# RWKV-style bidirectional chunked recurrence with a convolution branch and feed-forward layer

A Trainium2 kernel in Tile, and a series of changes to it. Each change is traced through the code, then its result is given.

The work is written as Python generators, each a task whose calls append ops with modelled costs. `od.run` picks ops from the tasks by modelled start time and priority, and Tile derives the semaphores from the order in which they are issued. A front phase projects, shifts and gates three groups of 384 columns per head pair and stores scaled queries, keys and transposed keys to DRAM, and a later phase runs the recurrence over 18 chunks of 64 and finishes with output projection and feed-forward layers. Matmul results go through eight PSUM banks handed out by `od.bank`. Shared SBUF buffers are protected by two things: conditions that a task yields on, such as `got` and `done`, which fix the order of issue, and Tile's tracked dependencies, which fix the order of execution.

## The inputs

The reference program's inputs, by name, type and shape:

~~~text
x_prompt: float32 [1, 128, 1024]
x_sample: float32 [1, 1024, 1024]
c: float32 [1, 1024]
state_rwkv_fwd: float32 [1, 1, 8, 64, 64]
state_rwkv_bwd: float32 [1, 1, 8, 64, 64]
c_ctx: float32 [1024]
w_mod: float32 [1, 1024, 6144]
b_mod: float32 [1, 6144]
norm1_g: float32 [1, 1024]
w_in: float32 [1, 1024, 3456]
mu_shift: float32 [1, 1920]
w0_f: float32 [1, 512]
w_w2_f: float32 [1, 64, 512]
w0_b: float32 [1, 512]
w_w2_b: float32 [1, 64, 512]
a0_f: float32 [1, 512]
w_a2_f: float32 [1, 64, 512]
a0_b: float32 [1, 512]
w_a2_b: float32 [1, 64, 512]
w_g2: float32 [1, 128, 512]
k_k: float32 [1, 512]
k_a: float32 [1, 512]
r_k: float32 [1, 8, 64]
ln_x_w: float32 [1, 512]
ln_x_b: float32 [1, 512]
conv_w: float32 [1, 3, 512]
conv_gain: float32 [1, 512]
w_out: float32 [1, 1024, 1024]
norm2_g: float32 [1, 1024]
w_ff1: float32 [1, 1024, 4096]
w_ff2: float32 [1, 4096, 1024]
final_g: float32 [1024]
~~~

## The kernel

This version passes the check below. Parts that the changes do not touch are left out, as marked.

~~~python
from contextlib import ExitStack
import concourse.bass as bass
import concourse.tile as tile
from concourse import mybir
from concourse._compat import with_exitstack
F32 = mybir.dt.float32
F32R = mybir.dt.float32r
F16 = mybir.dt.float16
AF = mybir.ActivationFunctionType
ALU = mybir.AluOpType
PSUM = bass.MemoryType.PSUM
DRAM = bass.MemoryType.DRAM
D = 1024
KD = D // 128
NT = 1152
TT = NT // 128
C = 64
NCH = NT // C
DFF = 4096
KAPPA = 0.6065306597126334
NN = 3
NW = NT // NN
class Order:
    HOP = {("pe", "dve"): 205.0, ("pe", "act"): 205.0, ("dve", "pe"): 145.0, ("act", "pe"): 175.0,
           ("act", "dve"): 150.0, ("dve", "act"): 130.0, ("act", "pool"): 170.0, ("pool", "dve"): 80.0,
           ("dve", "pool"): 150.0, ("pool", "act"): 110.0, ("pool", "pe"): 150.0}
    SLACK = 20.0
    GLUE = -1.0
    LOAD = 1290.0
    MODE = 110.0
    TICK, COLUMNS = 10240.0 / 3, 3000.0
    class Task:
        def __init__(self, od, prio, gen, need=1):
            self.gen, self.prio, self.need = gen, prio, need
            self.ops, self.cond, self.ready, self.next, self.eager = [], None, None, 0, False
            self.at, self.burst = 0.0, 0
            od.count += 1
            self.n = od.count
    def __init__(self):
        self.free = {"pe": 0.0, "dve": 0.0, "act": 0.0, "pool": 0.0, "dma": 0.0}
        self.log = {}
        self.columns = {}
        self.table, self.mode, self.burst = None, None, None
        self.sub = 0.0
        self.shared, self.slows = [], False
        self.tiles = {(r, c): 0.0 for r in (0, 1) for c in (0, 1)}
        self.cur = None
        self.count = 0
        self.tasks = []
        self.banks, self.refs, self.held = {}, {}, set()
    @staticmethod
    def box(ap):
        st = ap.ap[0][0]
        p0, f0 = (ap.offset // st, ap.offset % st) if st else (0, ap.offset)
        f1 = f0 + sum((n - 1) * s for s, n in ap.ap[1:]) + 1
        return ap.tensor.name, p0, p0 + ap.ap[0][1], f0, f1
    def room(self, ap):
        b = self.box(ap)
        return (b[0], 0, 128, 0, 1 << 20) if b[0] in self.banks else b
    def start(self, eng, bi, bo, pe=None):
        t = 0.0
        if pe:
            t = self.sub + pe[1] * (1 if self.warm(self.sub) else 2)
            t = max([t] + [self.tiles[x] for x in pe[4]])
        for wr, bs in ((False, bi), (True, bo)):
            for nm, p0, p1, f0, f1 in bs:
                for q0, q1, g0, g1, te_, en, w in self.log.get(nm, ()):
                    if (wr or w or nm in self.banks) and p0 < q1 and q0 < p1 and f0 < g1 and g0 < f1 and en != eng:
                        t = max(t, te_ + self.HOP.get((en, eng), 70.0))
        return t
    def emit(self, opts, outs, ins, fn, tail=0.0, pe=None, table=None):
        op = (opts, [self.room(a) for a in outs], [self.room(a) for a in ins], fn, tail, pe, table,
              self.cur is not None and self.cur.eager, self.cur.burst if self.cur is not None and pe else 0)
        if self.cur is None:
            return self.issue(op, self.choose(op)[1])
        for b in op[1] + op[2]:
            if b[0] in self.refs:
                self.refs[b[0]] += 1
        self.cur.ops.append(op)
    def post(self, fn):
        if self.cur is None:
            fn()
        else:
            self.cur.ops.append((None, (), (), fn, 0.0, None, None, False, 0))
    def choose(self, op, at=0.0):
        best = None
        for eng, dur in op[0]:
            t = max(self.free[eng], self.start(eng, op[2], op[1], op[5]), at)
            u = max(t, self.free[eng] + self.switch(op))
            if 0 < op[8] < 3:
                t = u = max(t, self.free[eng] + self.drain(op))
            e = u + self.slowed(op, eng, u, dur)
            if best is None or e < best[2]:
                best = (t if op[7] else u, eng, e)
        return best
    def slowed(self, op, eng, t, d):
        if eng != "dve" or not self.shared or any(b[0] in self.banks for b in op[1] + op[2]):
            return d
        e = t + d
        for s, f in self.shared:
            if s < e and t < f:
                e += min(e - max(s, t), f - max(s, t))
        return e - t
    def switch(self, op):
        return self.LOAD if op[6] and op[6] != self.table else 0.0
    def drain(self, op):
        if not op[5] or op[5][3] == self.mode:
            return 0.0
        return self.MODE + max(0.0, max(self.tiles.values()) - self.free["pe"])
    def warm(self, t):
        return self.columns.get(int(t / self.TICK) - 1, 0.0) >= self.COLUMNS
    def behind(self, target, grace):
        k = int(self.now / self.TICK)
        return self.columns.get(k, 0.0) < target * (self.now / self.TICK - k) - grace
    def lack(self, target, grace):
        k = int(self.now / self.TICK)
        f = (self.columns.get(k, 0.0) + grace) / target
        return (k + f if f < 1.0 else k + 1 + grace / target) * self.TICK
    def head(self, t):
        best, seen = None, set()
        for i, op in enumerate(t.ops[:32]):
            one = op[0] is not None and op[5] and len(op[5][4]) == 1
            if i and not one:
                break
            if not one or op[5][4] not in seen:
                r = self.choose(op, t.at)
                if best is None or r[0] < best[0][0] - 1.0:
# ... lines 128 to 134 left out
    def idle(self):
        return not any(t.ops for t in self.tasks)
# ... lines 137 to 167 left out
    def last(self, name):
        l = self.log.get(name)
        return max(e[4] for e in l) if l else 0.0
    def free_banks(self):
        return [n for n, r in self.refs.items() if not r and n not in self.held]
    def bank(self):
        fr = self.free_banks()
        assert fr, "no bank left"
        n = min(fr, key=self.last)
        if self.cur is not None:
            self.fresh.append(n)
            self.held.add(n)
        return self.banks[n]
    def wait(self, t):
        self.cur.at = max(self.cur.at, t)
    def spawn(self, *a):
        self.tasks.append(Order.Task(self, *a))
    def advance(self, t):
        self.cur, self.fresh = t, []
        try:
            t.cond = next(t.gen)
        except StopIteration:
            t.gen = None
        self.cur = None
        for n in self.fresh:
            self.held.discard(n)
        t.ready = None
    def run(self, tasks):
# ... lines 196 to 198 left out
        while self.tasks:
# ... lines 200 to 217 left out
            for t in self.tasks:
                if not t.ops:
                    continue
                if t.ready is None or t.ready[0] < self.free[t.ready[1]]:
                    t.ready, t.next = self.head(t)
            cand = [t for t in self.tasks if t.ops]
# ... lines 224 to 231 left out
            if (eng == "pe" and b is not None and b.ops and b.ready and b.ready[1] == "pe" and b.ops[0][8] > 1
                    and (b.ops[0][8] == 2 or b.ready[0] <= s0 + self.GLUE)):
                t = b
                s0 = max(s0, t.ready[0])
            r, n = self.head(t)
            if r != t.ready or n != t.next:
                t.ready, t.next = r, n
                if r[1] != eng or r[0] > s0 + self.SLACK:
                    continue
            op = t.ops.pop(n)
            for b in op[1] + op[2]:
                if b[0] in self.refs:
# ... lines 244 to 257 left out
):
    nc = tc.nc
    te, ve, se, ge, sy = nc.tensor, nc.vector, nc.scalar, nc.gpsimd, nc.sync
    od = Order()
    def size(ap):
        n = 1
        for _, c in ap.ap[1:]:
            n *= c
        return n
    def in_psum(ap):
        return ap.space == PSUM
    def aps(*xs):
        return [x for x in xs if isinstance(x, bass.AP)]
    def act(out, in_, func=AF.Copy, **kw):
        x = aps(kw.get("scale"), kw.get("bias"))
        d = (52 if in_psum(in_) else 94) + 47 * len(x) + size(in_) / 1.2
        od.emit([("act", d)], [out] + aps(kw.get("accum_out")), [in_] + x,
                lambda e: se.activation(out=out, in_=in_, func=func, **kw),
                table=TABLES.get(func))
    TABLES = {AF.Ln: "ln", AF.Exp: "exp", AF.Tanh: "exp"}
    def both_tables():
        def fn(e):
            se.add_instruction(mybir.InstLoadActFuncSet(
                name=nc.get_next_instruction_name(), engine=se.engine, ins=[], outs=[], act_func_set_id=6))
        TABLES[AF.Exp] = "ln"
        od.emit([("act", Order.LOAD)], [], [], fn)
        od.table = "ln"
    def engines(eng, d):
        return [(e, d[e]) for e in ((eng,) if isinstance(eng, str) else eng)]
    ENG = {"dve": ve, "act": se, "pool": ge}
    def tt(out, a, b, op, eng="dve"):
        n = size(out)
        od.emit(engines(eng, {"dve": 69 + n * 1.04, "pool": 240 + n * 2.25}), [out], [a, b],
                lambda e: ENG[e].tensor_tensor(out=out, in0=a, in1=b, op=op))
    def tsc(out, a, s1, op0, s2=None, op1=None, eng="dve"):
        n, x = size(out), aps(s1, s2)
        d = {"dve": 69 + 61 * len(x) + n * (1.04 if in_psum(a) or in_psum(out) else 0.52),
             "pool": 260 + n * 3.4}
        def fn(e):
            if op1 is None:
                return ENG[e].tensor_scalar(out=out, in0=a, scalar1=s1, scalar2=None, op0=op0)
            return ENG[e].tensor_scalar(out=out, in0=a, scalar1=s1, scalar2=s2, op0=op0, op1=op1)
        od.emit(engines(eng, d), [out], [a] + x, fn)
    def stt(out, a, s, b, op0, op1):
        od.emit([("dve", 69 + size(out) * 1.04 + 61 * len(aps(s)))], [out], [a, b] + aps(s),
                lambda e: ve.scalar_tensor_tensor(out=out, in0=a, scalar=s, in1=b, op0=op0, op1=op1))
    def cp(out, in_, eng=("dve", "act")):
        n = size(out)
        d = {"dve": 69 + n * (1.04 if in_psum(in_) else 0.52), "act": (52 if in_psum(in_) else 94) + n / 1.2,
             "pool": 240 + n * 2.25}
        od.emit(engines(eng, d), [out], [in_],
                lambda e: se.activation(out=out, in_=in_, func=AF.Copy) if e == "act"
                else ENG[e].tensor_copy(out=out, in_=in_))
    def mul(out, in_, s):
        n = size(out)
        d = {"dve": 130 + n * (1.04 if in_psum(in_) else 0.52), "act": (99 if in_psum(in_) else 141) + n / 1.2}
        od.emit(engines(("dve", "act"), d), [out], [in_, s],
                lambda e: se.activation(out=out, in_=in_, func=AF.Copy, scale=s) if e == "act"
                else ve.tensor_scalar(out=out, in0=in_, scalar1=s, scalar2=None, op0=ALU.mult))
    def lin(out, in_, s, b, eng=("dve", "act")):
        n = size(out)
        d = {"dve": 191 + n * (1.04 if in_psum(in_) else 0.52), "act": (146 if in_psum(in_) else 188) + n / 1.2}
        od.emit(engines(eng, d), [out], [in_, s, b],
                lambda e: se.activation(out=out, in_=in_, func=AF.Identity, scale=s, bias=b) if e == "act"
                else ve.tensor_scalar(out=out, in0=in_, scalar1=s, scalar2=b, op0=ALU.mult, op1=ALU.add))
    def scan(out, a, b):
        od.emit([("dve", 80 + size(out) * 1.04)], [out], [a, b],
                lambda e: ve.tensor_tensor_scan(out=out, data0=a, data1=b, initial=0.0, op0=ALU.mult, op1=ALU.add))
    def fill(out, v):
        od.emit([("pool", 80 + size(out) * 0.9)], [out], [], lambda e: ge.memset(out, v))
    ALL_TILES = ((0, 0), (0, 1), (1, 0), (1, 1))
    def half(ap):
        return 1 if od.box(ap)[1] >= 64 else 0
    def pe_op(out, lhsT, rhs, fn, parts=2):
        n, m = size(rhs), size(lhsT)
        f32 = lhsT.dtype == F32 and parts == 2
        ldw = (m / 1.2 if lhsT.dtype != F16 else 20.0) + 5.0
        part = n * (2 if lhsT.dtype == F32 else 1) / 2.4
        d = (part + max(part, ldw) if f32 else max(part, 26.0)) + (2.0 if m < 128 else 13.0)
        if f32 and m == 64:
            d = max(80.0, 0.75 * d)
        elif f32 and m == 32:
            d /= 4
        k = lhsT.ap[0][1]
        cols = n * m * k / 16384.0 * (2 * parts if lhsT.dtype == F32 else 1)
        tiles, step = ALL_TILES, 0.0
        if k == 64 and m == 64:
            d, ldw = (n * 4.0 / 2.4 + 10.0 if f32 else n / 2.4 + 5.0), 0.0
            cols *= 2
            tiles, step = ((half(lhsT), half(out)),), 12.0 if f32 else 6.0
        elif k == 64 and m == 128:
            d, ldw = n * (4 if f32 else 1) / 2.4 + 10.0, 0.0
            tiles, step = ((half(lhsT), 0), (half(lhsT), 1)), 12.0
        od.emit([("pe", d)], [out], [lhsT, rhs], fn, 0.0,
                (cols, ldw, f32, (k, m if m >= 64 else 32), tiles, step))
    def mm(out, lhsT, rhs, start=True, stop=True, **kw):
        pe_op(out, lhsT, rhs, lambda e: te.matmul(out, lhsT=lhsT, rhs=rhs, start=start, stop=stop, **kw))
    def tr(out, in_, identity):
        pe_op(out, in_, identity, lambda e: te.transpose(out=out, in_=in_, identity=identity), 1)
    def blocks_t(out, in_):
        od.emit([("dve", 69 + size(out) * 1.04)], [out], [in_], lambda e: ve.transpose(out=out, in_=in_))
    def dma(out, in_):
        n = size(out) * 4 * out.ap[0][1]
        od.emit([("dma", max(480.0, n / 350.0))], [out], [in_], lambda e: sy.dma_start(out=out, in_=in_), 1900.0)
    def split(src, hi, lo, eng="dve"):
        cp(hi, src)
        tt(lo, src, hi.bitcast(F32), ALU.subtract, eng)
    const = ctx.enter_context(tc.tile_pool(name="const", bufs=1))
    l_pool = ctx.enter_context(ExitStack())
    lp = l_pool.enter_context(tc.tile_pool(name="lora", bufs=1, side="right"))
    dram = ctx.enter_context(tc.tile_pool(name="dram", bufs=1, space=DRAM))
    p1 = ctx.enter_context(tc.tile_pool(name="p1", bufs=1))
    raws = [p1.tile([128, KD, 128], F32, name=f"raw{i}") for i in range(2)]
    w2s = [p1.tile([128, 2, KD, 128], F32R, name=f"w2_{i}") for i in range(2)]
    h_pool = ctx.enter_context(ExitStack())
    hT = h_pool.enter_context(tc.tile_pool(name="hT", bufs=1)).tile([128, 2, KD, NT], F32R, name="hT")
    sqs = h_pool.enter_context(tc.tile_pool(name="sqs", bufs=1)).tile([128, NT], F32, name="sqs")
    q_pool = ctx.enter_context(ExitStack())
    hp = q_pool.enter_context(tc.tile_pool(name="hp", bufs=1))
    fin_d = dram.tile([4, 2, 128, NT], F32, name="fin_d")
    qr_d = dram.tile([4, 2, 128, NCH, 2 * C], F32, name="qr_d")
    kb_d = dram.tile([4, 2, 128, NCH, 2 * C], F32, name="kb_d")
    kt_d = dram.tile([4, 2, 128, NCH, 2, C], F32, name="kt_d")
    v_d = dram.tile([4, 128, NCH, C], F32, name="v_d")
    o_d = dram.tile([8, 128, NT], F32, name="o_d")
    x1_d = dram.tile([TT, 128, D], F32, name="x1_d")
    gate_d = dram.tile([2, 2, D], F32, name="gate_d")
    def x_rows(i):
        return x_prompt[0] if i == 0 else x_sample[0, (i - 1) * 128:i * 128, :]
    def y_rows(i):
        return y_prompt[0] if i == 0 else y_sample[0, (i - 1) * 128:i * 128, :]
    HALF = ((0, slice(0, 64)), (1, slice(64, 128)))
    psum = ctx.enter_context(ExitStack())
    banks = psum.enter_context(tc.tile_pool(name="banks", bufs=1, space=PSUM))
    psum.enter_context(tc.manual_schedule())
    bank_t = [banks.tile([128, 512], F32, name=f"bank{i}") for i in range(8)]
    for b in bank_t:
        nm = od.box(b)[0]
        od.banks[nm], od.refs[nm] = b, 0
    def ps_get(shape, dt=F32):
        b = od.bank()
        n = 1
        for x in shape[1:]:
            n *= x
        v = (b if dt == F32 else b.bitcast(dt))[:, 0:n]
        if len(shape) == 3:
            v = v.rearrange("p (a b) -> p a b", b=shape[2])
        elif len(shape) == 4:
            v = v.rearrange("p (a b c) -> p a b c", b=shape[2], c=shape[3])
        return v
    def flag(f, *a):
        od.post(lambda: f(*a))
    def mark(d, key, v=True):
        od.post(lambda: d.__setitem__(key, v))
    def count(d, key=0):
        od.post(lambda: d.__setitem__(key, (d.get(key, 0) if isinstance(d, dict) else d[key]) + 1))
    def hold(ps):
        b = od.box(ps)[0]
        od.fresh.remove(b)
        return b
    def free(b):
        flag(od.held.discard, b)
    def part(state, end):
        while not end():
            if state[1] is not None:
                yield lambda: end() or state[1]()
                if not state[1]():
                    return
            try:
                state[1] = next(state[0])
            except StopIteration:
                return
            yield
    def warm_task(end):
        yield lambda: "eye" in ready and ("x", 0) in ready
        ps = ps_get([128, 2, 128])
        bank = hold(ps)
        while not end():
            od.wait(od.lack(WARM, 600.0))
            mm(ps, ident16, ident16.unsqueeze(1).to_broadcast([128, 2, 128]))
            yield
        free(bank)
    WARM = 4000.0
    ident = const.tile([128, 128], F32, name="ident")
# ... lines 442 to 444 left out
    sc_t = const.tile([128, KD, 32], F32, name="sc")
    fill(sc_t, 0.0)
    sc = sc_t[:, :, 0:2]
    sel = const.tile([128, 2], F32, name="sel")
# ... lines 449 to 451 left out
    eps = const.tile([128, 3], F32, name="eps")
# ... lines 453 to 455 left out
    one_half = const.tile([128, 1], F32, name="one_half")
    fill(one_half, 0.5)
    ident16 = const.tile([128, 128], F16, name="ident16")
    nident16 = const.tile([128, 128], F16, name="nident16")
    eye16 = lp.tile([128, C], F16, name="eye16")
    ones_blk = hp.tile([128, 128], F32, name="ones_blk")
    mean_blk = lp.tile([128, 128], F32, name="mean_blk")
    ones_full = const.tile([128, 128], F32, name="ones_full")
    scan_m = hp.tile([128, 6, C + 1], F32, name="scan_m")
    wmask = lp.tile([128, 2, 128], F32, name="wmask")
    lmask = lp.tile([128, 2, 6, C], F16, name="lmask")
    def aff(t, pattern, op, v, base, cm):
        od.emit([("pool", 200 + size(t) * 2.1)], [t], [t],
                lambda e: ge.affine_select(out=t, in_=t, pattern=pattern, compare_op=op, fill=v, base=base,
                                           channel_multiplier=cm))
# ... lines 471 to 501 left out
    prm = const.tile([128, 160], F32, name="prm")
# ... lines 503 to 508 left out
    for grp in groups:
        for nm, ap, n in grp:
            rows[nm] = n0
            n0 += n
    def par(nm, i):
        return prm[:, rows[nm] + i:rows[nm] + i + 1]
    der = const.tile([128, 72], F32, name="der")
    modc = const.tile([128, 48, 2], F32, name="modc")
    s1 = const.tile([128, KD, 2], F32, name="s1")
    s2 = const.tile([128, KD, 2], F32, name="s2")
    lw_w = hp.tile([128, 512], F32, name="lw_w")
    lw_a = hp.tile([128, 512], F32, name="lw_a")
    lw_g = hp.tile([128, 512], F32, name="lw_g")
    zin = lp.tile([128, 4, 2, C], F32, name="zin")
    th_w = hp.tile([128, NT], F32, name="th_w")
    al_s = hp.tile([128, NT], F32, name="al_s")
    sg_s = hp.tile([128, NT], F32, name="sg_s")
    def dcol(i):
        return der[:, i:i + 1]
# ... lines 528 to 532 left out
    def w_cols(w, b, n=1):
        return w[0, :, b * 128:(b + n) * 128].rearrange("(k p) c -> p k c", p=128)
# ... lines 535 to 563 left out
    with tc.tile_pool(name="p0w", bufs=1) as pw, tc.tile_pool(name="p0", bufs=1) as p0:
        wms = [pw.tile([128, KD, 256], F32, name=f"wm{i}") for i in range(4)]
        R0 = [pw.tile([128, 256], F32, name=f"R{i}") for i in range(2)]
        xs_t = [p0.tile([128, D], F32, name=f"xt{i}") for i in range(TT)]
        junk = hT[:, 1, KD - 1, 0:D]
        h32s = [sqs[:, 0:512], sqs[:, 512:D], p0.tile([128, 512], F32, name="h32")]
        prs = [p0.tile([128, 128], F32, name=f"pr{i}") for i in range(2)]
        zs = p0.tile([128, 4, 2, C], F32, name="zs")
        ss = p0.tile([128, 2, 16], F32, name="ss")
# ... lines 573 to 606 left out
        def zin_task():
            for d, st in ((0, st_f), (1, st_b)):
                dma(zs[:, :, d, :], st[0, 0].rearrange("(j h) v k -> (h v) j k", h=2))
            yield
            ps = ps_get([128, 4, 2, C])
            for j in range(4):
                for d in range(2):
                    for h, p in HALF:
                        mm(ps[p, j, d, :], zs[p, j, d, :], ident[p, p])
            cp(zin, ps)
        def x_task():
            for i in range(TT):
                dma(xs_t[i], x_rows(i))
            for a, b in ((0, 5), (5, 9)):
                for i in range(a, b):
                    act(junk, xs_t[i], AF.Square, accum_out=ss[:, 0, i:i + 1])
                act(ss[:, 1, a:b], ss[:, 0, a:b], AF.Ln, scale=1.0 / D, bias=eps[:, 2:3])
                act(ss[:, 1, a:b], ss[:, 1, a:b], AF.Exp, scale=-0.5)
                for i in range(a, b):
                    tsc(xs_t[i], xs_t[i], ss[:, 1, i:i + 1], ALU.mult, eng=("dve", "pool"))
                    mark(ready, ("x", i))
                yield
        def mod_in_task():
# ... lines 630 to 633 left out
            r = rows["n1"]
            for i, b in enumerate(order):
                yield from mod_rows(wms[i % 4], R0[i % 2], b, 2)
                if i + 4 < 8:
# ... lines 638 to 661 left out
            count(hdone)
        sp = [split_task(), None]
        od.run([(0, par_task(0)), (1, x_task()), (1, mod_in_task()), (2, h_task(0)), (2, h_task(1)), (2, h_task(2)),
                (3, par_task(1)), (3, part(sp, lambda: nsplit[0] >= 2)), (4, mask_task()), (5, zin_task()), (9, warm_task(lambda: hdone[0] == 3))])
    gm = lp.tile([128, 8, NCH], F32, name="gm")
    GROUPS = (1, 2, 0)
    TILES = [i for g in GROUPS for i in ((1, 2, 0) if g == 0 else range(3 * g, 3 * g + 3))]
    fs, ctx_f = q_pool, ctx.enter_context(ExitStack())
    if True:
        fw = fs.enter_context(tc.tile_pool(name="fw", bufs=1))
        wm = fw.tile([128, KD, 128], F32, name="wm")
        R1 = fw.tile([128, 128], F32, name="R1")
        gc, gr = fw.tile([128, 32], F32, name="gc"), R1[0:32]
        fz = fs.enter_context(tc.tile_pool(name="fz", bufs=1))
        def pads(pool, a, b, c):
            zp0[:] = [pool.tile([128, 130 + 4 * 66], F32, name=f"zp0_{i}") for i in range(a)]
            zpn[:] = [pool.tile([128, 6 * 66], F32, name=f"zpn_{i}") for i in range(b)]
            for z in zp0 + zpn:
                fill(z, 0.0)
            tmp[:] = [pool.tile([128, 6 * 66], F32, name=f"tmp{i}") for i in range(c)]
        zp0, zpn, tmp, zi, ti = [], [], [], [0, 0], [0]
        pads(fz, 2, 2, 3)
        def tl(name, shape, n, pool=None):
            return [(pool or fr).tile(shape, F32, name=f"{name}{i}") for i in range(n)]
        r_g, k_g = tl("r_g", [128, NW], 3, fz), tl("k_g", [128, NW], 3, fz)
        fr = fs.enter_context(tc.tile_pool(name="fr", bufs=1))
        v_g = tl("v_g", [128, NW], 3)
        vt_g = tl("vt_g", [128, 6, 2, 32], 1)
        kt_g = tl("kt_g", [128, 12, 2, 32], 1)
        kk_j = tl("kk_j", [128, NT], 1)[0]
        bt_g = tl("bt_g", [128, NW], 1)
        gl_g = tl("gl_g", [128, NW], 1)
        P_g = tl("P_g", [128, 6, C + 1], 2)
        Ep_g, En_g = tl("Ep_g", [128, 6, C + 1], 2), tl("En_g", [128, 6, C + 1], 2)
        a_g, kd_g = tl("a_g", [128, NW], 2), tl("kd_g", [128, NW], 2)
        qr_g, kb_g = tl("qr_g", [128, 6, 2, C], 2), tl("kb_g", [128, 6, 2, C], 2)
        cs_c = [fr.tile([128, 6 * 66], F32, name=f"cs{i}") for i in range(3)]
        oc_g = [fr.tile([128, NW], F32, name=f"oc{i}") for i in range(2)]
        got = {}
        done = {}
        def pad(n, bufs=None):
# ... lines 703 to 713 left out
        def rsh(ap, q):
            return ap if q is None else ap.rearrange("p (r q) -> p r q", q=64)
        def temp():
            ti[0] += 1
            return tmp[ti[0] % len(tmp)]
        def shifted(cb, n, ps, out, leave):
            z, views = pad(n)
            for v, _, _, sl, q in views:
                cp(v, rsh(ps[:, sl], q))
            leave()
            t, s = temp(), temp()
            for v, pv, nx, sl, q in views:
                tsc(rsh(t[:, sl], q), v, dcol(cb), ALU.mult)
                tt(rsh(s[:, sl], q), pv, nx, ALU.add)
            stt(out, s[:, 0:NW], dcol(15 + cb), t[:, 0:NW], ALU.mult, ALU.add)
        ct_g = [None] * 3
        def take(cb, n, ps, leave):
            gs = slice(n * NW, (n + 1) * NW)
            if cb == 12:
                shifted(cb, n, ps, th_w[:, gs], leave)
                act(th_w[:, gs], th_w[:, gs], AF.Tanh)
            elif cb == 13:
                shifted(cb, n, ps, al_s[:, gs], leave)
            elif cb == 14:
                shifted(cb, n, ps, sg_s[:, gs], leave)
                act(sg_s[:, gs], sg_s[:, gs], AF.Tanh, scale=0.5)
                tsc(sg_s[:, gs], sg_s[:, gs], 0.5, ALU.mult, 0.5, ALU.add)
                mark(got, ("sg", n))
            elif cb < 12:
                w, j = cb // 4, cb % 4
                i = (3 * j + n) % 3
                shifted(cb, n, ps, v_g[i] if w == 2 else (r_g, k_g)[w][i], leave)
                mark(got, ("rkv"[w], j, n))
            elif cb < 19:
# ... lines 748 to 800 left out
        def take_task(n):
            for _ in range(n):
                yield lambda: len(takes) > 0
                cb, g, ps, bank = takes.pop(0)
                take(cb, g, ps, lambda: free(bank))
                if cb >= 15:
                    count(ntake)
# ... lines 808 to 827 left out
        def use(q, *kinds):
            def f():
                for k in kinds:
                    used[k, q] = used.get((k, q), 0) + 1
                    if used[k, q] == {"r": 3, "k": 2, "v": 1}[k]:
                        done[k, q] = True
            od.post(f)
        gates = {}
        def gate_task():
            for j in range(4):
                cols = slice(128 * j, 128 * j + 128)
                for g in range(NN):
                    gs = slice(g * NW, (g + 1) * NW)
                    yield lambda: ("k", j, g) in got
                    for x, w, z in ((0, lw_w, th_w), (1, lw_a, al_s)):
# ... lines 843 to 848 left out
                        for d in range(2):
                            mark(gates, (x, d), (pss[d], bs[d]))
        def turned(dst, src):
            for a in range(4):
                h, c = a // 2, a % 2
                for t in range(2):
                    r = 64 * h + 32 * t
                    dma(dst[r:r + 32, :, 32 * c:32 * c + 32], src[32 * a:32 * a + 32, :, t, :])
        def front_task(d):
            P, Ep, En = P_g[d], Ep_g[d], En_g[d]
            a, kd = a_g[d], kd_g[d]
            def v3(t):
                return t.rearrange("p (c t) -> p c t", t=C)
            for j in range(4):
                for g in range(NN):
# ... lines 864 to 870 left out
                    free(bank)
                    flag(gates.pop, (0, d))
                    lin(P[:, :, 1:65], P[:, :, 1:65], one_half, one_half)
                    fill(P[:, :, 0:1], 0.0)
# ... lines 875 to 877 left out
                    free(bank)
                    flag(gates.pop, (1, d))
                    fl = "p c t -> p (c t)"
                    scan(P.rearrange(fl), scan_m.rearrange(fl), P.rearrange(fl))
                    act(Ep, P, AF.Exp, scale=-KAPPA)
                    act(En, P, AF.Exp, scale=KAPPA)
                    yield lambda: q < 1 or ("kd", q - 1) in done
                    lin(kd, a, dcol(58 + j), dcol(62 + j))
                    tt(kd, kd, k, ALU.mult)
                    mark(kd_done, (j, g, d))
                    cp(gm[:, 2 * j + d, 6 * g:6 * g + 6], Ep[:, :, 64], "act")
                    if d == 0:
                        eq, er, es = Ep[:, :, 0:64], Ep[:, :, 1:65], En[:, :, 1:65]
                    else:
                        eq, er, es = En[:, :, 1:65], En[:, :, 0:64], Ep[:, :, 0:64]
                    yield lambda: ("r", j, g) in got and (j, g) in kk_done
                    qr, kb = qr_g[d], kb_g[d]
                    stt(a, a, 1.0, kk_j[:, gs], ALU.add, ALU.mult)
                    tt(qr[:, :, 1, :], v3(r), er, ALU.mult)
                    stt(qr[:, :, 0, :], v3(kk_j[:, gs]), 2.0, eq, ALU.mult, ALU.mult)
                    count(kk_used, (j, g))
                    tt(kb[:, :, 1, :], v3(kd), es, ALU.mult)
                    tt(kb[:, :, 0, :], v3(a), es, ALU.mult)
                    use(q, "r", "k")
                    cs = slice(6 * g, 6 * g + 6)
                    dma(qr_d[j, d, :, cs, :], qr.rearrange("p c a t -> p c (a t)"))
                    dma(kb_d[j, d, :, cs, :], kb.rearrange("p c a t -> p c (a t)"))
                    yield lambda: len(kt_g) > 0
                    t = kt_g.pop()
                    blocks_t(t.rearrange("p c h k -> p (c h k)"), kb.rearrange("p c a t -> p (c a t)"))
                    turned(kt_d[j, d, :, cs].rearrange("p c a k -> p (c a) k"), t)
                    flag(kt_g.append, t)
        def value_task():
            for j in range(4):
                for g in range(NN):
                    gs = slice(g * NW, (g + 1) * NW)
                    q = 3 * j + g
                    yield lambda: (j, g, 0) in kd_done and (j, g, 1) in kd_done
                    t = bt_g[0]
                    tt(t, kd_g[0], kd_g[1], ALU.add)
                    mark(done, ("kd", q))
                    yield lambda: ("r", j, g) in got
                    stt(t, r_g[q % 3], par("rk", j), t, ALU.mult, ALU.mult)
                    use(q, "r")
                    yield lambda: ("v", j, g) in got
                    v, vt = v_g[q % 3], vt_g[0]
                    blocks_t(vt.rearrange("p c h k -> p (c h k)"), v)
                    turned(v_d[j, :, 6 * g:6 * g + 6, :], vt)
                    ps = ps_get([128, NW])
                    mm(ps, ones_blk, t)
                    tt(t, ps, v, ALU.mult)
                    use(q, "v")
                    yield lambda: ("sg", g) in got
                    ps = ps_get([128, NW])
                    mm(ps, lw_g[:, 128 * j:128 * j + 128], sg_s[:, gs])
                    mul(gl_g[0], ps, par("lnw", j))
                    stt(t, t, par("lnb", j), ps, ALU.add, ALU.mult)
                    dma(fin_d[j, 0, :, gs], gl_g[0])
                    dma(fin_d[j, 1, :, gs], t)
        PACE1 = 8000.0
        def mod_task():
            order = list(range(16, 48))
            t = od.free["pe"]
            for i, b in enumerate(order):
                dma(wm, w_cols(w_mod, b))
                yield
                od.wait(t + i * PACE1)
                yield from mod_rows(wm, R1, b, 1)
            for g, b in ((0, 16), (1, 40)):
                cp(gc[:, 16 * g:16 * g + 16].rearrange("p (w b) -> p w b", b=8),
                   modc[:, b:b + 8, :].rearrange("p b w -> p w b"))
            yield
            ps = ps_get([128, 128])[0:32]
            tr(ps, gc, ident)
            cp(gr, ps)
            dma(gate_d.rearrange("g w (b q) -> (g w b) q", q=128), gr)
            r = rows["n2"]
            n2b = prm[:, r:r + 8].unsqueeze(2).to_broadcast([128, 8, 2])
            stt(s2, modc[:, 32:40, :], 1.0, n2b, ALU.add, ALU.mult)
        numbered = list(enumerate(blocks))
        od.run([(0, part(sp, lambda: False)), (1, gate_task(), 4), (1, front_task(0), 0), (1, front_task(1), 0), (0, kk_task()),
                (2, value_task(), 2), (3, proj_task(numbered), 2), (1, take_task(81), 0), (2, mod_task(), 2),
                (9, warm_task(lambda: nproj[0] >= 2))])
        fs.close()
        rb = ctx_f.enter_context(tc.tile_pool(name="rb", bufs=1))
        both_tables()
        NSLOT, NWORK, NB, NU = 5, 4, 2, NCH // 2
        NX = 2 * NB
        SWAP = ((HALF[0][1], HALF[1][1]), (HALF[1][1], HALF[0][1]))
        class Box:
            pass
        def sb(name, shape, dt=F32):
            return rb.tile(shape, dt, name=name)
        y_t = [sb(f"y{i}", [128, NCH, C]) for i in range(2)]
        f1_g = [sb(f"f1{i}", [128, NW]) for i in range(3)]
        fg_g = [sb(f"fg{i}", [128, NW]) for i in range(3)]
        u0s = [sb(f"u0{i}", [128, 2, C]) for i in range(2)]
        zts = [sb(f"zt{i}", [128, 2, C]) for i in range(2)]
        slots = []
        for i in range(NSLOT):
            S = Box()
# ... lines 979 to 987 left out
        for i in range(NWORK):
            W = Box()
# ... lines 990 to 1000 left out
        def load_task():
            for n, (j, u) in enumerate(queue):
                yield lambda: len(slots) > 0
                Q = Box()
# ... lines 1005 to 1007 left out
                S = Q.S
# ... lines 1009 to 1018 left out
        def prep_worker(W):
            while True:
                yield lambda: len(loaded) > 0 or not more[0]
                if not loaded:
                    return
                Q = loaded.pop(0)
                more[0] -= 1
                od.cur.prio = 1 + 1e-3 * Q.n
                od.cur.burst = 3
                yield from prep_task(W, Q)
        def each(f, n=None):
            for i in range(NX):
                for x in range(n or 1):
                    for p, q in SWAP:
                        f(p, q, i, x) if n else f(p, q, i)
        def by_d(t):
            return t.rearrange("p (d n) c -> p d n c", d=2)
# ... lines 1036 to 1038 left out
            def level(l):
                return lmask[:, :, l, :].unsqueeze(2).to_broadcast([128, 2, NB, C])
# ... lines 1041 to 1059 left out
                def y(p, q):
                    return p if l == 1 else q
# ... lines 1062 to 1111 left out
        def both(f):
            for p, q in SWAP:
                f(p, q)
# ... lines 1115 to 1168 left out
        def chain_task():
            for j in range(4):
                for u in range(NU):
                    yield lambda: (j, u, "prep") in Qs
                    Q = Qs[j, u]
                    Z = Q.S.Z
# ... lines 1175 to 1184 left out
        def yout_task(Q):
# ... lines 1186 to 1212 left out
            flag(slots.append, S)
        def finish_task(j, g, f1, fg):
            yield lambda: all(yseen.get((j, c), 0) == 2 for c in range(6 * g, 6 * g + 6, NB))
            sl = slice(g * NW, (g + 1) * NW)
            y = y_t[j % len(y_t)].rearrange("p c t -> p (c t)")[:, sl]
            def mean(ps, x):
                for c in range(0, NW, 128):
                    both(lambda p, q: mm(ps[p, c:c + 128], mean_blk[p, p], x[p, c:c + 128]))
# ... lines 1221 to 1237 left out
        def finish_worker(g):
            for j in range(4):
                od.cur.eager = j == 3
                yield from finish_task(j, g, f1_g[g], fg_g[g])
        def conv_norm_task():
            od.cur.eager = True
            for n in range(NN):
                sl = slice(n * NW, (n + 1) * NW)
                yield lambda: ntake[0] > 33 + n
                ps = ps_get([128, NW])
                mm(ps, ones_full, sqs[:, sl])
                act(sqs[:, sl], ps, AF.Ln, scale=1.0 / 512, bias=eps[:, 2:3])
                act(sqs[:, sl], sqs[:, sl], AF.Exp, scale=-0.5)
                mark(ready, ("rs", n))
        def wo_task():
            g0 = rows["gain"]
            gain = prm[:, g0:g0 + 4].unsqueeze(2).to_broadcast([128, 4, 128])
            yield lambda: nsplit[0] == len(blocks)
            for c in range(KD):
                raw, sl = raws[c % 2], slice(c * 128, (c + 1) * 128)
                dma(raw, w_cols(w_out, c))
                yield lambda: nlast[0] > c // 3
                tt(raw[:, 4:8], raw[:, 4:8], gain, ALU.mult)
                split(raw, hT[:, 0, :, sl], hT[:, 1, :, sl])
            mark(ready, "wo")
# ... lines 1263 to 1280 left out
        def o3_task():
            for x, i in enumerate(TILES):
                sl = slice(i * 128, (i + 1) * 128)
                o32, o2 = raws[x % 2], o2s[x % 3]
                yield lambda: ("o", x) in ready and ("fin", 3, i // 3) in ready
                dma(o32[:, 3], o_d[3, :, sl])
                split(o32[:, 3], o2[:, 0, 3], o2[:, 1, 3])
                mark(ready, ("o3", x))
# ... lines 1289 to 1302 left out
        EARLY = 3
# ... lines 1304 to 1314 left out
    h2 = h2_pool.enter_context(tc.tile_pool(name="h2p", bufs=1, side="right")).tile([128, 2, KD, NT], F32R, name="h2")
# ... lines 1316 to 1319 left out
    NG = group_of[-1] + 1
    w2_f = []
    def w2_buf(m):
        return w1_f[(m + 1) % 2].rearrange("p a k c -> p a (k c)") if m == NB1 - 1 else w2_f[m % 3]
# ... lines 1324 to 1356 left out
    AHEAD = [3]
    fp_s, ff1_s = [ffw_task(), None], [ff1_task(), None]
    with tc.tile_pool(name="p3", bufs=1) as p3:
        def tl3(name, shape, n, dt=F32):
            return [p3.tile(shape, dt, name=f"{name}{i}") for i in range(n)]
        mxs, xts, h3s = tl3("mx", [128, D], 2), tl3("x3", [128, D], 2), tl3("h3", [128, 4, 128], 2)
        ss3 = tl3("ss", [128, 2], 2)
        ga = p3.tile([128, D], F32, name="ga")
# ... lines 1365 to 1403 left out
    fa = ctx.enter_context(tc.tile_pool(name="fa", bufs=1))
    raw_f.append(fa.tile([128, D], F32, name="rf"))
    w2_f += [fa.tile([128, 2, D], F32R, name=f"w2f{i}") for i in range(3)]
    rls = [fa.tile([128, NW], F32, name=f"rl{i}") for i in range(2)]
    f1_f = [fa.tile([128, 2, NT], F32R, name=f"f1f{i}") for i in range(4)]
    fb = ctx.enter_context(tc.tile_pool(name="fb", bufs=1))
    sf = fb.tile([128, 2, 16], F32, name="sf")
    facc = fb.tile([128, TT, D], F32, name="facc")
    f2q = []
    f1done = {}
    def f1_task():
        for x in range(NB1 * NN):
            yield lambda: len(f1q) > 0
            m, n, ps, bank = f1q.pop(0)
            AHEAD[0] = 2
            rl, f1, sl = rls[x % 2], f1_f[m % 4], slice(n * NW, (n + 1) * NW)
            act(rl, ps, AF.Relu)
            free(bank)
            tt(rl, rl, rl, ALU.mult)
            cp(f1[:, 0, sl], rl)
            tt(f1[:, 1, sl], rl, f1[:, 0, sl].bitcast(F32), ALU.subtract)
            mark(f1done, (m, n))
# ... lines 1426 to 1444 left out
    def f2_task():
        for x in range(NG * TT * 2):
            yield lambda: len(f2q) > 0
            g, i, n, ps, bank = f2q.pop(0)
            fs = facc[:, i, n * 512:(n + 1) * 512]
            if g == 0:
                act(fs, ps)
            else:
                tt(fs, ps, fs, ALU.add)
            free(bank)
            count(f2n)
    late = []
    def y_load_task():
        yield lambda: nff1[0] == NB1
        h2_pool.close()
        lt = ctx.enter_context(tc.tile_pool(name="late", bufs=1, side="right"))
        late[:] = [lt.tile([128, D], F32, name=f"late{i}") for i in range(12)]
        for w in range(2):
            dma(late[9 + w], gate_d[1, w:w + 1, :].to_broadcast([128, D]))
        dma(late[11], final_g.unsqueeze(0).to_broadcast([128, D]))
        for x, i in enumerate(TILES):
            dma(late[x], x1_d[i])
        mark(f1done, "late")
# ... lines 1468 to 1487 left out
_INS = ['x_prompt', 'x_sample', 'c', 'state_rwkv_fwd', 'state_rwkv_bwd', 'c_ctx', 'w_mod', 'b_mod',
# ... lines 1489 to 1491 left out
_OUTS = [((1, 128, 1024), 'float32'), ((1, 1024, 1024), 'float32'),
         ((1, 1, 8, 64, 64), 'float32'), ((1, 1, 8, 64, 64), 'float32')]
def kernel(**inputs):
# ... lines 1495 to 1501 left out
    for name in _INS:
        a = _np.ascontiguousarray(inputs[name])
        arrays[f"in_{name}_dram"] = a
        args.append(nc.dram_tensor(f"in_{name}_dram", a.shape, _mybir.dt.from_np(a.dtype), kind="ExternalInput").ap())
    for i, (shape, dtype) in enumerate(_OUTS):
        dt = _mybir.dt.from_np(_np.dtype(dtype))
        args.append(nc.dram_tensor(f"out_{i}_dram", shape, dt, kind="ExternalOutput").ap())
# ... lines 1509 to 1514 left out
~~~

## The check

Each version is built for the chip and then run in the instruction-level simulator with its race detector on. The run must end, and the outputs must be finite and agree with the reference within bounds. A version can fail by a data race (a PSUM bank conflict among them), a semaphore race, a deadlock, NaN or inf, wrong values, a read of memory that it has not written, or a refusal by the build. The simulator fills memory that was never written with NaN and refuses most reads of bytes that still belong to an earlier tile. Tile gives a tile its slot at its first write; tiles of one tag take their slots in the order in which the code first writes them, while other ready work may be reordered; a deadlock over slots is found when the kernel is built.

## Change 1, to the kernel above

~~~diff
--- before.py
+++ after.py
@@ -671,7 +671,7 @@
         fw = fs.enter_context(tc.tile_pool(name="fw", bufs=1))
         wm = fw.tile([128, KD, 128], F32, name="wm")
         R1 = fw.tile([128, 128], F32, name="R1")
-        gc, gr = fw.tile([128, 32], F32, name="gc"), R1[0:32]
+        gc, gr = fw.tile([128, 32], F32, name="gc"), fw.tile([32, 128], F32, name="gr")
         fz = fs.enter_context(tc.tile_pool(name="fz", bufs=1))
         def pads(pool, a, b, c):
             zp0[:] = [pool.tile([128, 130 + 4 * 66], F32, name=f"zp0_{i}") for i in range(a)]
@@ -686,8 +686,7 @@
         r_g, k_g = tl("r_g", [128, NW], 3, fz), tl("k_g", [128, NW], 3, fz)
         fr = fs.enter_context(tc.tile_pool(name="fr", bufs=1))
         v_g = tl("v_g", [128, NW], 3)
-        vt_g = tl("vt_g", [128, 6, 2, 32], 1)
-        kt_g = tl("kt_g", [128, 12, 2, 32], 1)
+        vt_g = tl("vt_g", [128, 6, 2, 32], 2)
         kk_j = tl("kk_j", [128, NT], 1)[0]
         bt_g = tl("bt_g", [128, NW], 1)
         gl_g = tl("gl_g", [128, NW], 1)
@@ -902,11 +901,10 @@
                     cs = slice(6 * g, 6 * g + 6)
                     dma(qr_d[j, d, :, cs, :], qr.rearrange("p c a t -> p c (a t)"))
                     dma(kb_d[j, d, :, cs, :], kb.rearrange("p c a t -> p c (a t)"))
-                    yield lambda: len(kt_g) > 0
-                    t = kt_g.pop()
-                    blocks_t(t.rearrange("p c h k -> p (c h k)"), kb.rearrange("p c a t -> p (c a t)"))
-                    turned(kt_d[j, d, :, cs].rearrange("p c a k -> p (c a) k"), t)
-                    flag(kt_g.append, t)
+                    for x, t in enumerate((Ep, En)):
+                        t = t.rearrange(fl)[:, 0:NW]
+                        blocks_t(t, kb[:, :, x, :])
+                        turned(kt_d[j, d, :, cs, x, :], t.rearrange("p (c h k) -> p c h k", h=2, k=32))
         def value_task():
             for j in range(4):
                 for g in range(NN):
~~~

The change gives `gr` its own tile and `vt_g` a second buffer, drops `kt_g`, and has `front_task` transpose the halves of `kb` into `Ep` and `En` and store them from there. Two things are to be checked: whether every reader of `Ep` and `En` precedes the `blocks_t` that overwrites it, and whether `blocks_t` pairs the strided `kb[:, :, x, :]` correctly with a flat output.

`P, Ep, En = P_g[d], Ep_g[d], En_g[d]` gives each `front_task` its own pair, written by two `act` calls. Then `cp(gm[...], Ep[:, :, 64], "act")` reads `Ep`, the ops into `qr` read `er` and `eq`, and the two `tt` calls into `kb` read `es`. All stand above the `blocks_t` calls in one generator. `head` goes past index 0 only for PE ops on a single tile, so these ops issue as written, and Tile turns that order into waits. The next group's `act` rewrites all 6 × 65 columns, and its wait on the stores comes from the same tracking.

`kb[:, :, x, :]` streams 6 chunks of 64 columns, which is 384 elements or 12 blocks of 32. The flat output `[:, 0:NW]` also has 384, so block 2c + h lands at column 64c + 32h, exactly what `"p (c h k) -> p c h k"` addresses. `turned` then moves [32, 6, 32] pieces into a [128, 6, 64] target.

Space per partition falls: `fr` loses 3072 bytes and gains 1536, and `fw` gains 512.

Verdict: it passes the check.

Result: the version passed the check.

## Change 2, to the kernel above

~~~diff
--- before.py
+++ after.py
@@ -902,11 +902,10 @@
                     cs = slice(6 * g, 6 * g + 6)
                     dma(qr_d[j, d, :, cs, :], qr.rearrange("p c a t -> p c (a t)"))
                     dma(kb_d[j, d, :, cs, :], kb.rearrange("p c a t -> p c (a t)"))
-                    yield lambda: len(kt_g) > 0
-                    t = kt_g.pop()
+                    t = kt_g[0]
                     blocks_t(t.rearrange("p c h k -> p (c h k)"), kb.rearrange("p c a t -> p (c a t)"))
-                    turned(kt_d[j, d, :, cs].rearrange("p c a k -> p (c a) k"), t)
-                    flag(kt_g.append, t)
+                    for x in range(2):
+                        turned(kt_d[j, d, :, cs, x, :], t.rearrange("p (c a) h k -> p c a h k", a=2)[:, :, x])
         def value_task():
             for j in range(4):
                 for g in range(NN):
~~~

The change makes both `front_task` instances use `kt_g[0]` directly, without the pop, wait and append, and stores it with one `turned` call per half. Two things are to be checked: whether the `[:, :, x]` view of `t` matches `kt_d[j, d, :, cs, x, :]`, and whether all `turned` stores of one `front_task` are issued before the other's `blocks_t` writes `kt_g[0]`.

`blocks_t` fills `t` in the order (c a t), so block 4c + 2a + h holds chunk c, half a. The view `t.rearrange("p (c a) h k -> p c a h k", a=2)[:, :, x]` is [128, 6, 2, 32] and selects a = x, and `turned` copies [32, 6, 32] pieces of it into `kt_d[j, d, :, cs, x, :]`. This place holds.

Both tasks now write the one tile `kt_g[0]`; the pop and append that kept a second owner out are deleted. One fill needs 16 stores, modelled at 480 each on the serial "dma" engine, 7680 in all. Both tasks are released by the same `("r", j, g) in got and (j, g) in kk_done`. `start` looks only at issued ops, and `en != eng` skips the other task's `blocks_t`, so the second `blocks_t` can be issued while stores of the first are pending.

Those stores then follow the overwrite, and Tile orders them faithfully behind it. `kt_d` of one direction receives keys scaled by `exp(KAPPA * P)` where `exp(-KAPPA * P)` belongs, or the reverse. The recurrence no longer cancels its factors, and nonfinite values reach `y_t`.

Verdict: it produces NaN or inf.

Result: the version produced NaN or inf.

~~~text
NonfiniteError: dt.float32@y0_4912_set:[[1152, 128], [1, 384]]_acted has 4086 nonfinite elements, 8.31298828125%
~~~

## Change 3, on top of change 1

~~~diff
--- before.py
+++ after.py
@@ -671,7 +671,7 @@
         fw = fs.enter_context(tc.tile_pool(name="fw", bufs=1))
         wm = fw.tile([128, KD, 128], F32, name="wm")
         R1 = fw.tile([128, 128], F32, name="R1")
-        gc, gr = fw.tile([128, 32], F32, name="gc"), fw.tile([32, 128], F32, name="gr")
+        gc, gr = fw.tile([128, 32], F32, name="gc"), R1[0:32]
         fz = fs.enter_context(tc.tile_pool(name="fz", bufs=1))
         def pads(pool, a, b, c):
             zp0[:] = [pool.tile([128, 130 + 4 * 66], F32, name=f"zp0_{i}") for i in range(a)]
@@ -686,7 +686,8 @@
         r_g, k_g = tl("r_g", [128, NW], 3, fz), tl("k_g", [128, NW], 3, fz)
         fr = fs.enter_context(tc.tile_pool(name="fr", bufs=1))
         v_g = tl("v_g", [128, NW], 3)
-        vt_g = tl("vt_g", [128, 6, 2, 32], 2)
+        vt_g = tl("vt_g", [128, 6, 2, 32], 1)
+        kt_g = tl("kt_g", [128, 12, 2, 32], 1)
         kk_j = tl("kk_j", [128, NT], 1)[0]
         bt_g = tl("bt_g", [128, NW], 1)
         gl_g = tl("gl_g", [128, NW], 1)
~~~

The change makes `gr` a view of `R1` again, returns `vt_g` to one buffer and allocates `kt_g` again, while `front_task` still transposes into `Ep` and `En`. Two things are to be checked: whether the `fr` pool fits and accepts a `kt_g` tile that nothing printed writes, and whether `mod_rows` is finished with `R1` before `cp(gr, ps)` overwrites its first 32 partitions.

Per partition, `fr` gives up the 1536 bytes of `vt_g1` and takes 3072 for `kt_g0`, while `fw` gives back the 512 bytes of `gr`. Both pools then hold tile for tile what the kernel at the top holds, 52,512 bytes in `fr` before padding, so the totals are the same. `value_task` indexes only `vt_g[0]`. `front_task` transposes into `Ep` and `En`, so `kt_g` is a reservation: a tile takes its slot at its first write, and one that is neither written nor read waits for no slot and yields no unwritten data.

`R1` is the row buffer passed to `mod_rows(wm, R1, b, 1)` for the 32 blocks from 16 to 47. `cp(gr, ps)` stands after that loop in the same `mod_task`. It is not a PE op, so `head` offers it only at index 0, when every op from the loop has been issued. Because `gr` is a view of `R1`, Tile sees the overlap and adds the waits.

The `dma` into `gate_d` reads the 32 rows next, and the loop has no block left to refill them.

Verdict: it passes the check.

Result: the version passed the check.
